# A change to a kernel

A Trainium2 kernel in Tile. Each change is traced through the code before it is run; then its result is given, and at the end why.

## The inputs

From the reference program:

~~~python
D_MODEL = 2048
BATCH = 1
SEQ = 256
DEPTH = 1
CTX_LEN = 256
GRID_W = 64
CHUNK = 128
EPS = 1e-6
ADA_CHUNKS = 6
R_HEADS = 8
R_DK = 64
R_DV = 128
R_QK = R_HEADS * R_DK
R_WIDTH = R_HEADS * R_DV
ROPE_BASE = 10000.0
M_HEADS = 4
M_DK = 128
M_DV = 256
M_QK = M_HEADS * M_DK
M_WIDTH = M_HEADS * M_DV
M_CONV = 3
M_N_GATES = 2 * 2 * M_HEADS
P_HEADS = 8
P_NKEYS = 128
P_EXPERTS = P_NKEYS * P_NKEYS
P_DQ = 256
P_TOPK = 16
P_BLOCK = 128
IN_SPLITS = (R_QK, R_QK, R_WIDTH, R_WIDTH, M_QK, M_QK, M_WIDTH, M_WIDTH, M_N_GATES, D_MODEL, D_MODEL)
IN_COLS = 2 * R_QK + 2 * R_WIDTH + 2 * M_QK + 2 * M_WIDTH + M_N_GATES + 2 * D_MODEL
N_MEM = 256
NEG = -1e30
POOL_WINDOWS = (2, 4, 8, 16)
POOL_GROUPS = 4
POOL_GW = D_MODEL // 8
POOL_W = POOL_GROUPS * POOL_GW
SWA_CONFIGS = ((128, 1), (512, 4), (2048, 16))
SWA_GROUPS = 3
SWA_HPG = 4
SWA_HEADS = SWA_GROUPS * SWA_HPG
HEAD_DIM = 128
SWA_QKV = SWA_HEADS * HEAD_DIM
SWA_OUT = SWA_HPG * HEAD_DIM
BLK = 128
GLA_HEADS = 4
def setup_inputs(seed=0):
    out = dict(first_inputs(seed))
    for name, value in second_inputs(seed + 1).items():
        if name != "x":
            out[name + "_2"] = value
    return out
def setup_inputs(seed=0):
    import zlib
    import numpy as np
    out = dict(_drawn_inputs(seed))
    spreads = {}
    factors = {}
    for name, (base, spread) in spreads.items():
        noise = np.random.default_rng([zlib.crc32(name.encode()), seed]).standard_normal(out[name].shape)
        drawn = base * np.exp(spread * noise) if base else spread * noise
        out[name] = jnp.asarray(drawn.astype(out[name].dtype))
    for name, factor in factors.items():
        out[name] = (out[name] * factor).astype(out[name].dtype)
    return out
~~~

## The kernel

This version passes the check below. Parts that the changes do not touch are left out, as marked.

~~~python
import math
from contextlib import ExitStack
import numpy as np
import concourse.bass as bass
import concourse.tile as tile
from concourse import mybir
from concourse.bass import MemoryType
F32 = mybir.dt.float32
F32R = mybir.dt.float32r
U32 = mybir.dt.uint32
AF = mybir.ActivationFunctionType
ALU = mybir.AluOpType
AX = mybir.AxisListType
P = 128
D = 2048
T = 256
KC = D // P
EPS = 1e-6
BIG = 1e30
R_H, R_DK, R_DV = 8, 64, 128
M_H, M_DK, M_DV = 4, 128, 256
P_H, P_NK, P_K = 8, 128, 16
NE = P_NK * P_NK
POOL_WINDOWS = (2, 4, 8, 16)
SWA_CONFIGS = ((128, 1), (512, 4), (2048, 16))
CHUNK = 64
WK = 2
WN = WK * 512
def _pack(parts):
    off, arrs, o = {}, [], 0
    for name, v in parts:
        v = np.ascontiguousarray(v, np.float32).reshape(P, -1)
        off[name] = (o, v.shape[1])
        o += v.shape[1]
        arrs.append(v)
    return np.concatenate(arrs, axis=1), off
def _constants():
# ... lines 38 to 56 left out
    same = (p[:, None] // CHUNK) == (p[None, :] // CHUNK)
    tribd = same & (p[:, None] <= p[None, :])
    base = [("ident", np.eye(P)), ("iota", np.tile(p, (P, 1))), ("iota16", np.tile(np.arange(16), (P, 1))),
# ... lines 60 to 83 left out
class Kern:
    def __init__(s, nc, tc, a, out, es):
        s.nc, s.tc, s.a, s.out, s.es = nc, tc, a, out, es
        s.side = iter(())
        s.uid = 0
    def pool(s, es, name, bufs, side="left", space=None):
        kw = dict(name=name, bufs=bufs)
        if space is not None:
            kw["space"] = space
        else:
            kw["side"] = side
            kw["reuse_waits"] = "tile"
        return es.enter_context(s.tc.tile_pool(**kw))
    def b(s):
        return s.pb.tile([P, 512], F32, name="b")
    def g(s):
        return s.pg.tile([P, 512], F32, name="g")
    def t2(s):
        return s.scr.tile([P, 512], F32, name="t2")
    def te(s):
        return s.scr.tile([P, 512], F32, name="te", bufs=4)
    def t2v(s):
        return s.scr.tile([P, 512], F32, name="t2")[:].rearrange("p (h i) -> p h i", h=4)
    def small(s, n, tag="sm", rows=P, dt=F32):
        return s.smp.tile([P, n], dt, name=tag)
    def row_bc(s, ap, off, n):
        return bass.AP(tensor=ap.tensor, offset=ap.offset + off, ap=[[0, P], [1, n]])
    def const(s, pool, key):
        arr, off = s.consts[key]
        t = pool.tile([P, arr.shape[1]], F32, name="c_" + key)
        s.nc.sync.dma_start(t[:], s.a["cst_" + key])
        return {k: t[:, o:o + n] for k, (o, n) in off.items()}
    def transpose(s, out, in_, k=P):
        s.nc.tensor.transpose(out, in_, s.ident[0:k, 0:k])
    def rstd(s, ss, n, cols):
        nc = s.nc
        r = s.small(cols, "rstd")
        nc.vector.tensor_scalar(r[:], ss, 1.0 / n if n else 1.0, EPS, op0=ALU.mult, op1=ALU.add)
        q = s.small(cols, "rstd")
        nc.scalar.sqrt(q[:], r[:])
        r2 = s.small(cols, "rstd2")
        nc.vector.reciprocal(r2[:], q[:])
        return r2
# ... lines 127 to 139 left out
    def wtile(s, src, n, lo_eng=None):
        nc = s.nc
        raw = s.stg.tile([P, WN], F32, name="raw", bufs=s.RAW)
        dst = raw[:, :n]
        if len(src.shape) == 3:
            dst = dst.rearrange("p (k n) -> p k n", k=src.shape[1])
        nc.sync.dma_start(dst, src)
        hi = s.stg.tile([P, WN], F32R, name="whi", bufs=s.HL)
        lo = s.stg.tile([P, WN], F32R, name="wlo", bufs=s.HL)
        nc.scalar.copy(hi[:, :n], raw[:, :n])
        (lo_eng or s.lo_eng()).tensor_sub(lo[:, :n], raw[:, :n], hi[:, :n].bitcast(F32))
        return hi, lo
    def lo_eng(s):
        s.uid += 1
        a, b = s.pool_share
        return s.nc.gpsimd if s.uid % b < a else s.nc.vector
    def gemm(s, xs, w, n0, nn, K, evac, k0=0):
# ... lines 157 to 159 left out
        for kk in range(ka, kb, WK):
            src = w[kk * P:(kk + WK) * P, n0:n0 + nn].rearrange("(k p) n -> p k n", p=P)
            hi, lo = s.wtile(src, WK * nn)
            for i, (xh, xl, c0, t) in enumerate(xs):
# ... lines 164 to 170 left out
                if kk + WK == kb:
                    evac(i, ps[i])
            next(s.side, None)
    def split(s, hi, lo, src):
        s.nc.scalar.copy(hi, src)
        s.nc.vector.tensor_sub(lo, src, hi.bitcast(F32))
    def tm_to_T(s, tm, hi, lo, c0, t, n=4):
        ps = s.b()
        for j in range(n):
            s.transpose(ps[:, j * P:(j + 1) * P], tm[:, j * P:(j + 1) * P])
        sl = slice(t * P, t * P + P)
        src = ps[:, :n * P].rearrange("p (c t) -> p c t", c=n)
        s.split(hi[:, c0:c0 + n, sl], lo[:, c0:c0 + n, sl], src)
    def tm_to_fm(s, tm, dst, n=4):
        ps = s.b()
        for j in range(n):
            s.transpose(ps[:, j * P:(j + 1) * P], tm[:, j * P:(j + 1) * P])
        s.nc.scalar.copy(dst, ps[:, :n * P].rearrange("p (c t) -> p c t", c=n))
    def sumsq(s, xt):
        ss = s.small(8, "ssn")
        s3 = ss[:].rearrange("p (t q) -> p t q", t=2)
        for t in range(2):
            for q in range(4):
                j = s.t2()
                s.nc.scalar.activation(j[:], xt[t][q // 2][:, (q % 2) * 512:(q % 2 + 1) * 512], AF.Square,
                                       accum_out=s3[:, t, q:q + 1])
        return s3
    def scale_rows(s, xt, ss):
        nc = s.nc
        for t in range(2):
            s1 = s.small(1, "ss1")
            nc.vector.tensor_reduce(s1[:], ss[:, t, :], AX.X, ALU.add)
            r = s.rstd(s1[:], D, 1)
            for q in range(4):
                v = xt[t][q // 2][:, (q % 2) * 512:(q % 2 + 1) * 512]
                nc.vector.tensor_scalar(v, v, r[:, 0:1], None, op0=ALU.mult)
# ... lines 207 to 223 left out
                        nc.vector.tensor_scalar(h[:, js], ps[:, js], A[:, c:c + 1], None, op0=ALU.mult)
                sl = slice(t * P, t * P + P)
                src = h[:, :n * P].rearrange("p (c t) -> p c t", c=n)
                s.split(hi[:, cc:cc + n, sl], lo[:, cc:cc + n, sl], src)
    def ada_first(s, c0, n, sh, sc):
        nc = s.nc
        ps = s.b()
        w = n * P
        hw = w // 2
        per = WN // (2 * w)
        for k in range(0, KC, per):
            raw = s.stg.tile([P, WN], F32, name="raw", bufs=s.RAW)
            r4 = raw[:].rearrange("p (b k n) -> p b k n", b=2, k=per)
            for b in range(2):
                src = s.a["w_ada"][k * P:(k + per) * P, b * D + c0 * P:b * D + c0 * P + w]
                nc.sync.dma_start(r4[:, b], src.rearrange("(k p) n -> p k n", p=P))
            for kk in range(per):
                for g in range(4):
                    nc.tensor.matmul(ps[32 * g:32 * g + 32, :hw], s.cs[:, k + kk, :],
                                     r4[:, g // 2, kk, (g % 2) * hw:(g % 2 + 1) * hw],
                                     start=(k + kk == 0), stop=(k + kk == KC - 1), tile_position=(0, 32 * g))
        rows = s.t2()
        nc.scalar.copy(rows[:, :hw], ps[:, :hw])
        pt = s.b()
        nq = hw // P
        for q in range(nq):
            s.transpose(pt[:, q * P:(q + 1) * P], rows[:, q * P:(q + 1) * P])
        p4 = pt[:, :nq * P].rearrange("p (q g r) -> p q g r", q=nq, g=4)
        for b, dst in ((0, sh), (1, sc)):
            bc = s.col["b_ada"][:, b * KC + c0:b * KC + c0 + n].rearrange("p (g q) -> p g q", g=2)
            for r in range(2):
                d = dst[:, r, c0:c0 + n].rearrange("p (g q) -> p g q", g=2)
                nc.vector.tensor_tensor(d, p4[:, :, 2 * b:2 * b + 2, r].rearrange("p q g -> p g q"), bc, op=ALU.add)
    def ada_rest(s):
        nc = s.nc
        cb = [s.s4(), s.s4()]
        for q in range(2):
            nc.sync.dma_start(cb[q], s.row_bc(s.a["c"], q * 1024, 1024))
            nc.scalar.activation(cb[q], cb[q], AF.Silu)
        part = s.keep.tile([P, 64, 2], F32, name="adapart")
        for n in range(64):
            for q in range(2):
                raw = s.stg.tile([P, WN], F32, name="raw", bufs=s.RAW)
                nc.sync.dma_start(raw[:, :1024], s.a["w_adaT"][n * P:(n + 1) * P, q * 1024:(q + 1) * 1024])
                nc.vector.scalar_tensor_tensor(raw[:, :1024], raw[:, :1024], 1.0, cb[q], op0=ALU.mult, op1=ALU.mult,
                                               accum_out=part[:, n, q:q + 1])
                if (n, q) != (63, 1):
                    yield
        s.ac = s.keep.tile([P, 64], F32, name="ac")
        nc.vector.tensor_tensor(s.ac[:], part[:, :, 0], part[:, :, 1], op=ALU.add)
        nc.vector.tensor_tensor(s.ac[:], s.ac[:], s.col["b_ada"][:, 32:96], op=ALU.add)
        yield
    def ada_row(s, j, n):
        nc = s.nc
        ps = s.b()
        for q in range(4):
            c = (j - 2) * KC + n * 4 + q
            nc.tensor.matmul(ps[:, q * P:(q + 1) * P], s.ac[:, c:c + 1].to_broadcast([P, P]), s.ident,
                             start=True, stop=True)
        gt = s.t2()
        nc.scalar.copy(gt[:], ps[:])
        return gt
    def build(s):
        nc, tc, a, es = s.nc, s.tc, s.a, s.es
        s.RAW, s.HL = 5, 3
        s.pool_share = (0, 1)
        s.consts = _constants()
        s.keep = s.pool(es, "keep", 1)
        s.smp = s.pool(es, "smp", 3)
        s.stg = s.pool(es, "stg", 2)
        s.scr = s.pool(es, "scr", 6)
        s.t1p = s.pool(es, "t1p", 1)
        s.pg = s.pool(es, "pg", 4, space=MemoryType.PSUM)
        s.pb = s.pool(es, "pb", 4, space=MemoryType.PSUM)
        s.dp = es.enter_context(tc.tile_pool(name="dramp", bufs=1, space=MemoryType.DRAM))
        cb = s.const(s.keep, "base")
        s.ident, s.iota, s.iota16 = cb["ident"], cb["iota"], cb["iota16"]
        s.posk = cb["posk"].rearrange("p (t d) -> p t d", t=2)
        colt = s.keep.tile([P, s.ncol], F32, name="colt")
        nc.sync.dma_start(colt[:], a["cols"])
        s.col = {k: colt[:, o:o + n] for k, (o, n) in s.coloff.items()}
        s.cs = s.keep.tile([P, KC, 32], F32, name="cs")
        nc.vector.memset(s.cs[:], 0.0)
        nc.scalar.activation(s.cs[:, :, 0:2], s.col["cc"].rearrange("p (k r) -> p k r", r=2), AF.Silu)
        s.x1d = s.dp.tile([2, P, D], F32, name="x1d")
        s.xfd = s.dp.tile([2, P, D], F32, name="xfd")
        s.gd = s.dp.tile([P, P_NK // 4, T, 4], F32, name="gd")
        s.block1()
        if s.stop == "x1":
            return s.dump(s.x1d)
        s.peer()
        if s.stop == "xf":
            return s.dump(s.xfd)
        s.block2()
    def dump(s, d):
        for t in range(2):
            s.nc.sync.dma_start(s.out[t * P:(t + 1) * P], d[t])
    def t1(s):
        return (s.t1p.tile([P, KC, T], F32R, name="T1h"), s.t1p.tile([P, KC, T], F32R, name="T1l"))
    def h3t(s):
        return (s.hp.tile([P, KC, T], F32R, name="Hh"), s.hp.tile([P, KC, T], F32R, name="Hl"))
    def t0(s):
        return (s.t0p.tile([P, KC, T], F32R, name="T0h"), s.t0p.tile([P, KC, T], F32R, name="T0l"))
    def block1(s):
        nc, a = s.nc, s.a
        es0 = ExitStack()
        s.s4p = s.pool(es0, "s4p", s.S4, side="right")
        est = ExitStack()
        s.t0p = s.pool(est, "t0p", 1, side="right")
        def load2(src):
            r = [[s.s4(), s.s4()] for _ in range(2)]
            for t in range(2):
                for q in range(2):
                    nc.sync.dma_start(r[t][q], src[t * P:(t + 1) * P, q * 1024:(q + 1) * 1024])
            return r
        xt, ct = load2(a["x"]), load2(a["ctx"])
        for v in (xt, ct):
            s.scale_rows(v, s.sumsq(v))
        sh = s.keep.tile([P, 2, KC], F32, name="shc")
        sc = s.keep.tile([P, 2, KC], F32, name="scc")
        hx, hc = s.t1(), s.t0()
        xs4 = [(h[0], h[1], 0, t) for h in (hx, hc) for t in range(2)]
        rk = [s.s4((2, 512)) for _ in range(2)]
        rv = [[s.s4() for _ in range(2)] for _ in range(2)]
        def first_cols(n, first):
            def ev(i, ps):
                q, t = divmod(i, 2)
                dst = rk[q][:, t, :] if n == 0 else rv[q][t][:, (n - 1) * 512:n * 512]
                if first:
                    nc.scalar.copy(dst, ps[:])
                else:
                    nc.vector.tensor_tensor(dst, ps[:], dst, op=ALU.add)
            return ev
        c0 = 0
        for n in (2, 2, 4, 4, 4):
            cs = slice(c0, c0 + n)
            s.ada_first(c0, n, sh, sc)
            for r, (v, h) in enumerate(((xt, hx), (ct, hc))):
                nc.vector.scalar_tensor_tensor(sc[:, r, cs], sc[:, r, cs], 1.0, s.col["norm1_g"][:, cs],
                                               op0=ALU.add, op1=ALU.mult)
                s.affine_T(v, sc[:, r], sh[:, r], h[0], h[1], c0, c0 + n)
            for b in range(3):
                s.gemm(xs4, a["w_a"], 512 * b, 512, n * P, first_cols(b, c0 == 0), k0=c0 * P)
            c0 += n
        merged = s.mixers1(xs4, rk, rv[0], rv[1], est)
        s.finish1(merged)
        s.est.close()
        es0.close()
    def s4(s, shape=(1024,), pool=None):
        n = int(np.prod(shape))
        t = (pool or s.s4p).tile([P, 1032], F32, name="s4")
        v = t[:, :n]
        if len(shape) == 2:
            v = v.rearrange("p (a b) -> p a b", a=shape[0])
        elif len(shape) == 3:
            v = v.rearrange("p (a b c) -> p a b c", a=shape[0], b=shape[1])
        return v
    def mixers1(s, xs4, rk, rv, crv, est):
        nc, a = s.nc, s.a
        V, G, ACT, PE = nc.vector, nc.gpsimd, nc.scalar, nc.tensor
        lg = s.keep.tile([P, 16], F32, name="lg")
        lgq = s.keep.tile([P, 8], F32, name="lgq")
# ... lines 386 to 391 left out
        kdec = s.keep.tile([P, 2, 8, 2], F32, name="kdec")
# ... lines 393 to 395 left out
        gbias = s.keep.tile([P, 16], F32, name="gbias")
# ... lines 397 to 403 left out
        def rotary(ps, t, cn, sn, out):
            p3 = ps.rearrange("p (h d) -> p h d", h=8)
            x, y = s.t2(), s.t2()
            x3 = x[:].rearrange("p (h d) -> p h d", h=8)
            y3 = y[:].rearrange("p (h d) -> p h d", h=8)
            V.tensor_tensor(x3, p3, rv3[cn][:, t, None, :].to_broadcast([P, 8, 64]), op=ALU.mult)
            V.tensor_tensor(y3[:, :, 0:32], p3[:, :, 32:64],
                            rv3[sn][:, t, None, 0:32].to_broadcast([P, 8, 32]), op=ALU.mult)
            V.tensor_tensor(y3[:, :, 32:64], p3[:, :, 0:32],
                            rv3[sn][:, t, None, 32:64].to_broadcast([P, 8, 32]), op=ALU.mult)
            for o in out:
                G.tensor_tensor(o, x3, y3, op=ALU.add)
        def conv(raw, cw0, dst, scale):
            for c in range(4):
                z = s.t2()
                zz = z[:, :T]
                w = wcv[:, cw0 + c, :]
                V.tensor_scalar(zz, raw[:, c, :], w[:, 1:2], None, op0=ALU.mult)
                V.scalar_tensor_tensor(zz[:, 1:], raw[:, c, :T - 1], w[:, 0:1], zz[:, 1:],
                                       op0=ALU.mult, op1=ALU.add)
                V.scalar_tensor_tensor(zz[:, :T - 1], raw[:, c, 1:], w[:, 2:3], zz[:, :T - 1],
                                       op0=ALU.mult, op1=ALU.add)
                if scale == 1.0:
                    ACT.activation(dst[:, c, :], zz, AF.Silu)
                else:
                    ACT.activation(z[:, T:], zz, AF.Silu)
                    G.tensor_scalar(dst[:, c, :], z[:, T:], scale, None, op0=ALU.mult)
        kT = s.s4((4, T))
        ckd = [s.s4((8, 2, 64)) for _ in range(2)]
        for t in range(2):
            k = s.t2()
            rotary(rk[0][:, t, :], t, "ck", "sk", [k[:].rearrange("p (h d) -> p h d", h=8)])
            s.tm_to_fm(k, kT[:, :, t * P:(t + 1) * P])
            p3 = rk[1][:, t, :].rearrange("p (h d) -> p h d", h=8)
            for d in range(2):
                V.scalar_tensor_tensor(ckd[t][:, :, d, :], p3, 0.125, kdec[:, t, :, d, None].to_broadcast([P, 8, 64]),
                                       op0=ALU.mult, op1=ALU.mult)
        Sr = s.s4((8, P))
        for hq in range(2):
            ps = s.b()
            for j in range(4):
                h = 4 * hq + j
                for t in range(2):
                    PE.matmul(ps[:, j * P:(j + 1) * P], ckd[t][:, h].rearrange("p d k -> p (d k)"),
                              crv[t][:, h * P:(h + 1) * P], start=(t == 0), stop=(t == 1))
            ACT.copy(Sr[:, 4 * hq:4 * hq + 4, :], ps[:].rearrange("p (h e) -> p h e", h=4))
        mkraw = [s.s4((4, T)), s.s4((4, T))]
        def ev_mk(i, ps):
            k = s.t2()
            ACT.copy(k[:], ps[:])
            s.tm_to_fm(k, mkraw[i // 2][:, :, (i % 2) * P:(i % 2 + 1) * P])
        s.gemm(xs4, a["w_a"], 1536, 512, D, ev_mk)
        mkT = s.s4((4, T))
        cmkT = s.s4((4, T))
        conv(mkraw[0], 4, mkT, M_DK ** -0.5)
        conv(mkraw[1], 4, cmkT, M_DK ** -0.5)
        cmk = s.s4((2, 512))
        for t in range(2):
            ps = s.b()
            for h in range(4):
                s.transpose(ps[:, h * P:(h + 1) * P], cmkT[:, h, t * P:(t + 1) * P])
            ACT.copy(cmk[:, t, :], ps[:])
        vp = [[s.s4((4, 257)) for _ in range(2)] for _ in range(2)]
        gts = [s.keep.tile([P, 2, 16], F32, name=f"gts{q}") for q in range(2)]
        for q in range(2):
            for t in range(2):
                V.memset(vp[q][t][:, :, 256:257], 1.0)
        def ev_mv(c0, nn):
            def f(i, ps):
                q, t = divmod(i, 2)
                c = c0
                while c < min(c0 + nn, 1024):
                    h = c // 256
                    e = min((h + 1) * 256, c0 + nn, 1024)
                    ACT.copy(vp[q][t][:, h, c - h * 256:e - h * 256], ps[:, c - c0:e - c0])
                    c = e
                if c0 + nn > 1024:
                    V.tensor_tensor(gts[q][:, t, :], ps[:, 1024 - c0:1040 - c0], gbias[:], op=ALU.add)
            return f
        for c0, nn in ((0, 512), (512, 264), (776, 264)):
            s.gemm(xs4, a["w_a"], 2048 + c0, nn, D, ev_mv(c0, nn))
        est.close()
        esx = ExitStack()
        s4x = s.pool(esx, "s4x", s.S4X, side="right")
        def sx(shape=(1024,)):
            return s.s4(shape, s4x)
# ... lines 490 to 499 left out
        ones4 = s.keep.tile([4, P], F32, name="ones4")
        V.memset(ones4[:], 1.0)
        sp = []
        for q in range(2):
            f = gts[q][:].rearrange("p t (d g h) -> p t d g h", d=2, g=2)[:, :, :, 1, :]
            spq = s.keep.tile([P, 2, 2, 4], F32, name=f"sp{q}")
# ... lines 506 to 509 left out
        def rows(q, d):
# ... lines 511 to 513 left out
            nB = s.rowp.tile([4, T], F32, name="nB")
# ... lines 515 to 518 left out
            u = s.rowp.tile([4, T], F32, name="u")
# ... lines 520 to 523 left out
            uc = s.keep.tile([P, 2, 4], F32, name=f"uc{q}{d}")
            ACT.copy(uc[:].rearrange("p t h -> p (t h)"), ps[:, 0:8])
            return nB, u, uc
        def bc4(col, name):
            dg = s.rowp.tile([4, 4], F32, name="dg")
            V.tensor_scalar(dg[:], s.ident[0:4, 0:4], col, None, op0=ALU.mult)
            ps = s.b()
            PE.matmul(ps[:, 0:4], ones4[:], dg[:], start=True, stop=True)
            r = s.keep.tile([P, 4], F32, name=name)
            ACT.copy(r[:], ps[:, 0:4])
            return r
        esr = ExitStack()
        s.rowp = s.pool(esr, "rowp", 2, side="right")
        Cst, mpc, mpb = [], [], []
        for d in range(2):
            nB, u, uc = rows(1, d)
            mc = s.rowp.tile([4, 1], F32, name="mc")
            V.tensor_reduce(mc[:], u[:], AX.X, ALU.max)
            V.tensor_scalar(mc[:], mc[:], 0.0, None, op0=ALU.max)
            mb = bc4(mc[:], f"mcb{d}")
            wc = s.small(8, "wc")
            V.tensor_tensor(wc[:].rearrange("p (t h) -> p t h", t=2), uc[:],
                            mb[:, None, :].to_broadcast([P, 2, 4]), op=ALU.subtract)
            wce = s.small(8, "wce")
            ACT.activation(wce[:], wc[:], AF.Exp)
            mp = s.keep.tile([4, 1], F32, name=f"mp{d}")
            e = T - 1 if d == 0 else 0
            V.tensor_tensor(mp[:], mc[:], nB[:, e:e + 1], op=ALU.subtract)
            mpc.append(mp)
            mpb.append(bc4(mp[:], f"mpb{d}"))
            kw = s.s4((2, 4, P))
            V.tensor_tensor(kw, cmk.rearrange("p t (h k) -> p t h k", h=4),
                            wce[:].rearrange("p (t h) -> p t h", t=2)[:, :, :, None].to_broadcast([P, 2, 4, P]),
                            op=ALU.mult)
            C = s.s4((4, 257))
            for h in range(4):
                ps = s.b()
                for t in range(2):
                    PE.matmul(ps[:, 0:257], kw[:, t, h, :], vp[1][t][:, h, :], start=(t == 0), stop=(t == 1))
                ACT.copy(C[:, h, :], ps[:, 0:257])
            Cst.append(C)
        s.side = s.ada_rest()
        xs2 = xs4[:2]
        qT = [sx((4, T)) for _ in range(2)]
        def ev_rq(i, ps):
            qd = sx((8, 2, 64))
            rotary(ps[:], i, "cq", "sq", [qd[:, :, 0, :], qd[:, :, 1, :]])
            qf = qd.rearrange("p h j k -> p (h j k)")
            for n in range(2):
                s.tm_to_fm(qf[:, n * 512:(n + 1) * 512], qT[n][:, :, i * P:(i + 1) * P])
        s.gemm(xs2, a["w_b"], 0, 512, D, ev_rq)
        mqraw = sx((4, T))
        def ev_mq(i, ps):
            k = s.t2()
            ACT.copy(k[:], ps[:])
            s.tm_to_fm(k, mqraw[:, :, i * P:(i + 1) * P])
        s.gemm(xs2, a["w_b"], 512, 512, D, ev_mq)
        arr, off = s.consts["ret"]
        rt = {}
        for nm, o2 in (("r1", 0), ("r2", 384)):
            o, n = off[nm]
            nc.sync.dma_start(at_t[1][:, o2:o2 + n], a["cst_ret"][:, o:o + n])
            rt[nm] = at_t[1][:, o2:o2 + n]
        yr = [s.s4() for _ in range(2)]
        for hq in range(2):
            py = [s.b() for _ in range(2)]
            for j in range(4):
                h = 4 * hq + j
                e1, e2 = s.t2(), s.t2()
                ACT.activation(e1[:, :384], rt["r1"], AF.Exp, scale=lg[:, h:h + 1])
                ACT.activation(e2[:, :384], rt["r2"], AF.Exp, scale=lg[:, 8 + h:9 + h])
                G.tensor_tensor(e1[:, :384], e1[:, :384], e2[:, :384], op=ALU.mult)
                G.tensor_tensor(e1[:, P:2 * P], e1[:, P:2 * P], s.ident, op=ALU.add)
                dq = s.t2()
                ACT.activation(dq[:, :T], rc["posq"], AF.Exp, scale=lgq[:, h:h + 1])
                G.tensor_tensor(dq[:, T:], qT[hq][:, j, :], dq[:, :T], op=ALU.mult)
                r0 = 64 * (h % 2)
                pa = s.b()
                pt = s.t2()
                for st in range(2):
                    PE.matmul(pa[:, st * T:(st + 1) * T], kT[r0:r0 + 64, h // 2, st * P:(st + 1) * P],
                              qT[hq][r0:r0 + 64, j, :], start=True, stop=True)
                    V.tensor_tensor(pt[:, st * T:(st + 1) * T], pa[:, st * T:(st + 1) * T],
                                    e1[:, P * (1 - st):P * (1 - st) + T], op=ALU.mult)
# ... lines 608 to 619 left out
        zr = s.rowp.tile([4, 1], F32, name="zr", bufs=1)
        V.memset(zr[:], 0.0)
        for d in range(2):
            nB, u, uc = rows(0, d)
            M = s.rowp.tile([4, T], F32, name=f"M{d}", bufs=1)
            rv_ = slice(None) if d == 0 else slice(None, None, -1)
            V.tensor_tensor_scan(M[:, rv_], zr[:].to_broadcast([4, T]), u[:, rv_], mpc[d][:], ALU.add, ALU.max)
            gr = s.rowp.tile([4, T], F32, name="gr", bufs=1)
# ... lines 628 to 632 left out
            gc = s.keep.tile([P, 2, 4], F32, name=f"gc{d}")
# ... lines 634 to 684 left out
        for t in range(2):
            s.head_norm(ym[t], ym[t], 4, 256)
        esr.close()
        esx.close()
        s.est = ExitStack()
        s.t0p = s.pool(s.est, "t0r", 1, side="right")
        yT = s.t0()
        for y, w0, c0, fn in ((yr, 1024, 0, AF.Silu), (ym, 2048, 8, AF.Sigmoid)):
            for n in range(2):
                def ev(i, ps, n=n, y=y, fn=fn, c0=c0):
                    z = s.te()
                    ACT.activation(z[:], ps[:], fn)
                    yf = y[i] if len(y[i].shape) == 2 else y[i].rearrange("p h e -> p (h e)")
                    V.tensor_tensor(z[:], z[:], yf[:, n * 512:(n + 1) * 512], op=ALU.mult)
                    s.tm_to_T(z, yT[0], yT[1], c0 + 4 * n, i)
                s.gemm(xs2, a["w_b"], w0 + 512 * n, 512, D, ev)
        acc = [[s.s4() for _ in range(2)] for _ in range(2)]
        for br, (w0, wo, c0) in enumerate(((3072, "w_ret_out", 0), (5120, "w_mlstm_out", 8))):
            for n in range(4):
                s.gated(xs2, a["w_b"], w0 + 512 * n, None, yT, c0, a[wo], 512 * n, 1024, acc, n, br == 0)
        for _ in s.side:
            pass
        merged = s.t1()
# ... lines 708 to 714 left out
        def ev_g(i, ps):
            z = s.te()
            if gbias is None:
                nc.scalar.activation(z[:], ps[:], AF.Sigmoid)
            else:
                nc.vector.tensor_tensor(z[:], ps[:], gbias[:], op=ALU.add)
                nc.scalar.activation(z[:], z[:], AF.Sigmoid)
            sig[i] = z
        def ev_o(i, ps):
            dst = acc[i][n // 2][:, (n % 2) * 512:(n % 2 + 1) * 512]
            if first:
                nc.vector.tensor_tensor(dst, ps[:], sig[i][:], op=ALU.mult)
            else:
                nc.vector.tensor_tensor(sig[i][:], ps[:], sig[i][:], op=ALU.mult)
                nc.vector.tensor_tensor(dst, dst, sig[i][:], op=ALU.add)
        s.gemm(xs2, wg, g0, 512, D, ev_g)
        s.gemm([(yT[0], yT[1], c0, 0), (yT[0], yT[1], c0, 1)], wo, n0, 512, K, ev_o)
    def head_norm(s, src, dst, H, n):
        nc = s.nc
        st = s.small(6 * H, "bst")
        mv = s.small(2 * H, "bmv")
        for h in range(H):
            nc.vector.bn_stats(st[:, 6 * h:6 * h + 6], src[:, h, :])
            nc.vector.bn_aggr(mv[:, 2 * h:2 * h + 2], st[:, 6 * h:6 * h + 6])
        m2 = mv[:].rearrange("p (h c) -> p h c", c=2)
        r = s.rstd(m2[:, :, 1], None, H)
        for h in range(H):
            nc.vector.tensor_scalar(dst[:, h, :], src[:, h, :], m2[:, h, 0:1], r[:, h:h + 1],
                                    op0=ALU.subtract, op1=ALU.mult)
    def finish1(s, merged):
        nc, a = s.nc, s.a
        x1 = [[s.s4() for _ in range(2)] for _ in range(2)]
        ss = s.keep.tile([P, 2, 4], F32, name="ss_x1")
        for n in range(4):
            gt = s.ada_row(2, n)
            def ev(i, ps, n=n, gt=gt):
                xb = s.t2()
                nc.sync.dma_start(xb[:], a["x"][i * P:(i + 1) * P, n * 512:(n + 1) * 512])
                z = s.t2()
                nc.vector.tensor_tensor(z[:], ps[:], gt[:], op=ALU.mult)
                dst = x1[i][n // 2][:, (n % 2) * 512:(n % 2 + 1) * 512]
                nc.gpsimd.tensor_tensor(dst, z[:], xb[:], op=ALU.add)
                nc.gpsimd.dma_start(s.x1d[i, :, n * 512:(n + 1) * 512], dst)
                nc.scalar.activation(z[:], dst, AF.Square, accum_out=ss[:, i, n:n + 1])
            s.gemm([(merged[0], merged[1], 0, 0), (merged[0], merged[1], 0, 1)], a["w_out"], 512 * n, 512, D, ev)
        A2 = s.keep.tile([P, KC], F32, name="A2")
        nc.vector.scalar_tensor_tensor(A2[:], s.ac[:, 2 * KC:3 * KC], 1.0, s.col["norm2_g"], op0=ALU.add, op1=ALU.mult)
        s.h2 = s.t1()
        s.scale_rows(x1, ss)
        s.affine_T(x1, A2, s.ac[:, KC:2 * KC], s.h2[0], s.h2[1])
    def peer(s):
        nc, a = s.nc, s.a
        V, G, ACT, PE = nc.vector, nc.gpsimd, nc.scalar, nc.tensor
        es = ExitStack()
        gsp = s.pool(es, "gsp", s.GS)
        def gs(shape):
            n = int(np.prod(shape))
            v = gsp.tile([P, 1024], F32, name="gs")[:, :n]
            if len(shape) == 2:
                v = v.rearrange("p (a b) -> p a b", a=shape[0])
            elif len(shape) == 3:
                v = v.rearrange("p (a b c) -> p a b c", a=shape[0], b=shape[1])
            return v
        h2 = s.h2
        xs2 = [(h2[0], h2[1], 0, 0), (h2[0], h2[1], 0, 1)]
        es_r = ExitStack()
        rp = s.pool(es_r, "rp", 1, side="right")
        s.pool_share = s.SHARE
        keys = [gs((8, P)) for _ in range(2)]
        for q in range(2):
            nc.sync.dma_start(keys[q], a["keysT"][:, q * 8:(q + 1) * 8, :])
        sv_ = [rp.tile([P, 8, 2, P_K], F32, name=f"sv{t}") for t in range(2)]
        si_ = [rp.tile([P, 8, 2, P_K], U32, name=f"si{t}") for t in range(2)]
        for n in range(4):
            qT = gs((4, T))
            def ev(i, ps, qT=qT):
                k = s.t2()
                ACT.copy(k[:], ps[:])
                s.tm_to_fm(k, qT[:, :, i * P:(i + 1) * P])
            s.gemm(xs2, a["peer_query"], 512 * n, 512, D, ev)
            for t in range(2):
                ps = s.b()
                for j in range(4):
                    hp = 4 * n + j
                    PE.matmul(ps[:, j * P:(j + 1) * P], qT[:, j, t * P:(t + 1) * P], keys[hp // 8][:, hp % 8, :],
                              start=True, stop=True)
                sc = s.t2()
                ACT.copy(sc[:], ps[:])
                for j in range(4):
                    h, p_ = divmod(4 * n + j, 2)
                    s.top16(sc[:, j * P:(j + 1) * P], sv_[t][:, h, p_, :], si_[t][:, h, p_, :])
        eT = [rp.tile([P, T], F32, name=f"eT{q}") for q in range(3)]
        for t in range(2):
            tsl = slice(t * P, (t + 1) * P)
            sv, si = sv_[t], si_[t]
            sif = rp.tile([P, 8, 2, P_K], F32, name="sif")
            V.tensor_copy(sif[:], si[:])
            bs = rp.tile([P, 8, P_K], F32, name="bs")
            bi = rp.tile([P, 8, P_K], U32, name="bi")
            for hh in range(2):
                cand = gs((4, 16, 16))
                hs = slice(4 * hh, 4 * hh + 4)
                G.tensor_tensor(cand, sv[:, hs, 0, :, None].to_broadcast([P, 4, 16, 16]),
                                sv[:, hs, 1, None, :].to_broadcast([P, 4, 16, 16]), op=ALU.add)
                for j in range(4):
                    s.top16(cand[:, j].rearrange("p a b -> p (a b)"), bs[:, 4 * hh + j, :], bi[:, 4 * hh + j, :])
            ab = []
            for q, (op, imm) in enumerate(((ALU.logical_shift_right, 4), (ALU.bitwise_and, 15))):
                u = rp.tile([P, P], U32, name="abu")
                V.tensor_scalar(u[:], bi[:].rearrange("p h k -> p (h k)"), imm, None, op0=op)
                f = rp.tile([P, P], F32, name=f"abf{q}")
                V.tensor_copy(f[:], u[:])
                ab.append(f)
            for q in range(2):
                idx = rp.tile([P, P], F32, name=f"idx{q}")
                for hh in range(2):
                    oh = gs((64, 16))
                    hs = slice(64 * hh, 64 * hh + 64)
                    V.tensor_tensor(oh, ab[q][:, hs, None].to_broadcast([P, 64, 16]),
                                    s.iota16[:, None, :].to_broadcast([P, 64, 16]), op=ALU.is_equal)
                    o4 = oh.rearrange("p (h k) a -> p h k a", h=4)
                    V.tensor_tensor(o4, o4, sif[:, 4 * hh:4 * hh + 4, q, None, :].to_broadcast([P, 4, 16, 16]),
                                    op=ALU.mult)
                    V.tensor_reduce(idx[:, hs], oh, AX.X, ALU.add)
                ps = s.b()
                s.transpose(ps[:, 0:P], idx[:])
                ACT.copy(eT[q][:, tsl], ps[:, 0:P])
            gx = rp.tile([P, 8, P_K], F32, name="gx")
            V.tensor_tensor(gx[:], bs[:], bs[:, :, 0:1].to_broadcast([P, 8, P_K]), op=ALU.subtract)
            ACT.activation(gx[:], gx[:], AF.Exp)
            den = s.small(8, "gden")
            V.tensor_reduce(den[:], gx[:], AX.X, ALU.add)
            rd = s.small(8, "grd")
            V.reciprocal(rd[:], den[:])
            V.tensor_tensor(gx[:], gx[:], rd[:, :, None].to_broadcast([P, 8, P_K]), op=ALU.mult)
            ps = s.b()
            s.transpose(ps[:, 0:P], gx[:].rearrange("p h k -> p (h k)"))
            ACT.copy(eT[2][:, tsl], ps[:, 0:P])
            for tg in range(4):
                gb = rp.tile([P, 32, 32, 4], F32, name="Gb", bufs=2)
                for t4 in range(8):
                    c = t * P + tg * 32 + t4 * 4
                    oj, oi = s.t2(), s.t2()
                    oj3 = oj[:].rearrange("p (t n) -> p t n", t=4)
                    oi3 = oi[:].rearrange("p (t n) -> p t n", t=4)
                    it = s.iota[:, None, :].to_broadcast([P, 4, P])
                    V.tensor_tensor(oj3, it, eT[1][:, c:c + 4, None].to_broadcast([P, 4, P]), op=ALU.is_equal)
                    if t4 % 2:
                        for q in range(4):
                            V.tensor_scalar(oi3[:, q, :], s.iota, eT[0][:, c + q:c + q + 1],
                                            eT[2][:, c + q:c + q + 1], op0=ALU.is_equal, op1=ALU.mult)
                    else:
                        V.tensor_tensor(oi3, it, eT[0][:, c:c + 4, None].to_broadcast([P, 4, P]), op=ALU.is_equal)
                        for q in range(4):
                            ACT.activation(oi3[:, q, :], oi3[:, q, :], AF.Copy, scale=eT[2][:, c + q:c + q + 1])
                    ps = s.b()
                    for q in range(4):
                        PE.matmul(ps[:, q * P:(q + 1) * P], oj3[:, q, :], oi3[:, q, :], start=True, stop=True)
                    ACT.copy(gb[:, :, t4 * 4:t4 * 4 + 4, :],
                             ps[:].rearrange("p (t i r) -> p i t r", t=4, r=4))
                for q in range(2):
                    iq = slice(16 * q, 16 * q + 16)
                    nc.sync.dma_start(s.gd[:, iq, t * P + tg * 32:t * P + tg * 32 + 32, :], gb[:, iq])
        es_r.close()
        NG = NE // 512
        gS = [None] * NG
        def S_group(g):
            gS[g] = gs((4, T))
            def ev(i, ps):
                z = s.te()
                ACT.activation(z[:], ps[:], AF.Gelu)
                pt = s.g()
                for c in range(4):
                    s.transpose(pt[:, c * P:(c + 1) * P], z[:, c * P:(c + 1) * P])
                ACT.copy(gS[g][:, :, i * P:(i + 1) * P], pt[:].rearrange("p (c t) -> p c t", c=4))
            s.gemm(xs2, a["downT"], 512 * g, 512, D, ev)
        es_c = ExitStack()
        cp = s.pool(es_c, "cp", 4, side="right")
        acc = [[None, None], [None, None]]
        mem = None
        def coef(g):
            gr = cp.tile([P, T, 4], F32, name="gr", bufs=2)
            nc.sync.dma_start(gr[:], s.gd[:, g])
            G.tensor_tensor(gS[g], gS[g], gr[:].rearrange("p t c -> p c t"), op=ALU.mult)
            ch = cp.tile([P, 4, T], F32R, name="ch")
            cl = cp.tile([P, 4, T], F32R, name="cl")
            s.split(ch[:], cl[:], gS[g])
            return ch, cl
        def up(sc, cf):
            for hf in range(2):
                ps = [[s.b() for _ in range(2)] for _ in range(2)]
                UK = WN // 1024
                for c2 in range(16 // UK):
                    e0 = (16 * sc + UK * c2) * P
                    src = a["peer_up"][e0:e0 + UK * P, hf * 1024:(hf + 1) * 1024].rearrange("(k p) n -> p k n", p=P)
                    hi, lo = s.wtile(src, WN)
                    for t in range(2):
                        for k in range(UK):
                            c = UK * c2 + k
# ... lines 914 to 921 left out
                        if c2 == 16 // UK - 1:
                            if acc[t][hf] is None:
                                acc[t][hf] = gs((1024,))
                                for n in range(2):
                                    ACT.copy(acc[t][hf][:, n * 512:(n + 1) * 512], ps[t][n][:])
# ... lines 927 to 931 left out
        for sc in range(NG // 4):
            while nxt < min(NG, 4 * sc + s.LOOK):
                S_group(nxt)
                nxt += 1
                if nxt == s.LOOK:
                    s.pool_share = (0, 1)
            if nxt == NG and mem is None:
                mem = [[gs((1024,)) for _ in range(2)] for _ in range(2)]
                for t in range(2):
                    for q in range(2):
# ... lines 942 to 945 left out
            up(sc, [coef(4 * sc + q) for q in range(4)])
        es_c.close()
        s.es_h = ExitStack()
        s.hp = s.pool(s.es_h, "hp", 1, side="right")
        ss = s.keep.tile([P, 2, 4], F32, name="ss_x2")
        for n in range(4):
# ... lines 952 to 959 left out
        ss2 = s.keep.tile([P, 2, 4], F32, name="ss_xf")
# ... lines 961 to 973 left out
        s.affine_T(acc, s.col["g_pre"], None, s.h3[0], s.h3[1])
        es.close()
    def top16(s, x, vals, idx):
        nc = s.nc
        n = x.shape[1]
        w = s.t2()
        nc.vector.max(vals[:, 0:8], x)
        nc.vector.max_index(idx[:, 0:8], vals[:, 0:8], x)
        nc.vector.match_replace(w[:, :n], vals[:, 0:8], x, -3.0e38)
        nc.vector.max(vals[:, 8:16], w[:, :n])
        nc.vector.max_index(idx[:, 8:16], vals[:, 8:16], w[:, :n])
    def block2(s):
        nc, a = s.nc, s.a
        V, G, ACT, PE = nc.vector, nc.gpsimd, nc.scalar, nc.tensor
        es = ExitStack()
        s.s4p = s.pool(es, "s4q", s.S4B)
        s.t3p = s.pool(es, "t3p", 4)
        h3 = s.h3
        xs2 = [(h3[0], h3[1], 0, 0), (h3[0], h3[1], 0, 1)]
        W = a["w_in_2"]
        scale = P ** -0.5
        kmT, vm = s.s4((4, T)), s.s4((2, 512))
        def ev_k(i, ps):
            k = s.t2()
            ACT.copy(k[:], ps[:])
            s.tm_to_fm(k, kmT[:, :, i * P:(i + 1) * P])
# ... lines 1000 to 1003 left out
        def proj(n0, dst, fn=None):
            def ev(i, ps):
                if fn is None:
                    ACT.copy(dst(i), ps[:])
                else:
                    ACT.activation(dst(i), ps[:], fn)
            s.gemm(xs2, W, n0, 512, D, ev)
        def proj_T(n0, dst):
            def ev(i, ps):
                k = s.t2()
                ACT.copy(k[:], ps[:])
                s.tm_to_fm(k, dst[:, :, i * P:(i + 1) * P])
            s.gemm(xs2, W, n0, 512, D, ev)
# ... lines 1017 to 1020 left out
        for t in range(2):
# ... lines 1022 to 1024 left out
            for j in range(4):
                pq = s.b()
                PE.matmul(pq[:, :T], mqT[:, j, t * P:(t + 1) * P], kmT[:, j, :], start=True, stop=True)
                S = s.t2()
# ... lines 1029 to 1054 left out
        for t in range(2):
# ... lines 1056 to 1058 left out
            for j in range(4):
# ... lines 1060 to 1062 left out
                S = s.t3("t3s")
# ... lines 1064 to 1136 left out
        def ev_cg(c0, nn):
            def f(i, ps):
                e = min(nn, 1024 - c0)
                ACT.activation(cg[i][:, c0:c0 + e], ps[:, :e], AF.Silu)
                if e < nn:
                    lr = s.small(16, "lr")
                    V.tensor_copy(lr[:], ps[:, e:nn])
                    pp = s.b()
                    s.transpose(pp[0:16, 0:P], lr[:])
                    ACT.copy(lrT[0:16, i * P:(i + 1) * P], pp[0:16, 0:P])
            return f
# ... lines 1148 to 1244 left out
        for step, (br, wo, c0, K) in enumerate(((0, "w_br_pool_2", 0, 1024), (1, "w_br_swa_2", 8, 512),
# ... lines 1246 to 1250 left out
            for n in range(4):
                gb = s.t2()
                nc.sync.dma_start(gb[:], s.row_bc(a["b_merge_2"], br * 2048 + n * 512, 512))
                s.gated(xs2, W, 11280 + br * 2048 + n * 512, gb, yT, c0, a[wo], 512 * n, K, acc, n, step == 0)
        merged = s.h3t()
        for n in range(4):
# ... lines 1257 to 1260 left out
        ss = s.keep.tile([P, 2, 4], F32, name="ss_y")
# ... lines 1262 to 1264 left out
        for n in range(4):
            gp = s.t2()
            nc.sync.dma_start(gp[:], s.row_bc(a["g_post_2"], n * 512, 512))
            def ev(i, ps, n=n, gp=gp):
                z = s.t2()
                ACT.activation(z[:], ps[:], AF.Square, accum_out=ss[:, i, n:n + 1])
                V.tensor_tensor(y[i][n // 2][:, (n % 2) * 512:(n % 2 + 1) * 512], ps[:], gp[:], op=ALU.mult)
            s.gemm([(merged[0], merged[1], 0, 0), (merged[0], merged[1], 0, 1)], a["w_out_2"], 512 * n, 512, D, ev)
        for i in range(2):
            s1 = s.small(1, "ss1")
            V.tensor_reduce(s1[:], ss[:, i, :], AX.X, ALU.add)
            r = s.rstd(s1[:], D, 1)
            for n in range(4):
                sl = slice((n % 2) * 512, (n % 2 + 1) * 512)
                v, x_ = y[i][n // 2][:, sl], xf[i][n // 2][:, sl]
                if n < 3:
                    V.scalar_tensor_tensor(v, v, r[:, 0:1], x_, op0=ALU.mult, op1=ALU.add)
                else:
                    ACT.activation(v, v, AF.Copy, scale=r[:, 0:1])
                    G.tensor_tensor(v, v, x_, op=ALU.add)
                (nc.sync, nc.scalar)[n % 2].dma_start(s.out[i * P:(i + 1) * P, n * 512:(n + 1) * 512], v)
        es.close()
        s.es_h.close()
    def t3(s, name):
        return s.t3p.tile([P, 768], F32, name="t3")
    def softmax(s, S, rden):
        nc = s.nc
        m = s.small(1, "smx")
        nc.vector.tensor_reduce(m[:], S, AX.X, ALU.max, negate=True)
        d = s.small(1, "smd")
        nc.scalar.activation(S, S, AF.Exp, bias=m[:, 0:1], accum_out=d[:])
        nc.vector.reciprocal(rden, d[:])
Kern.S4 = 14
Kern.S4X = 7
Kern.S4B = 14
Kern.GS = 14
Kern.LOOK = 10
Kern.SHARE = (1, 1)
def _arrays(inputs):
    f = {k: np.asarray(v) for k, v in inputs.items()}
    def col(v):
        return np.ascontiguousarray(v.reshape(-1, P).T)
    w = f["w_in"][0]
    o = np.cumsum([0, 512, 512, 1024, 1024, 512, 512, 1024, 1024, 16, 2048, 2048])
    rq, rk, rv, rg, mq, mk, mv, mo, mg, gr, gm = (w[:, o[i]:o[i + 1]] for i in range(11))
    parts = [("b_ada", col(f["b_ada"][0])), ("norm1_g", col(f["norm1_g"][0])), ("norm2_g", col(f["norm2_g"][0])),
             ("g_mem", col(f["g_mem_2"][0])), ("g_pre", col(f["g_pre_2"][0])),
             ("m_conv", f["m_conv"][0].reshape(3, 8, P).transpose(2, 1, 0).reshape(P, 24)),
             ("cc", np.stack([f["c"][0].reshape(KC, P).T, f["c_ctx"].reshape(KC, P).T], axis=-1).reshape(P, 2 * KC))]
    cols, coloff = _pack(parts)
    arrays = {
        "x": f["x"][0], "ctx": f["ctx"][0], "mem_2": f["mem_2"][0], "cols": cols,
        "w_ada": f["w_ada"][0][:, :2 * D], "w_adaT": f["w_ada"][0][:, 2 * D:].T, "c": f["c"][0],
        "w_a": np.concatenate([rk, rv, mk, mv, mg], axis=1),
        "w_b": np.concatenate([rq, mq, rg, mo, gr, gm], axis=1),
        "ret_decay": f["ret_decay"][0].reshape(16), "m_gate_bias": f["m_gate_bias"][0].reshape(16),
        "w_ret_out": f["w_ret_out"][0], "w_mlstm_out": f["w_mlstm_out"][0], "w_out": f["w_out"][0],
        "peer_query": f["peer_query"][0],
        "keysT": f["peer_keys"][0].reshape(16, P, P).transpose(2, 0, 1),
        "downT": f["peer_down"][0].T, "peer_up": f["peer_up"][0], "final_g": f["final_g"],
        "w_in_2": f["w_in_2"][0], "b_merge_2": f["b_merge_2"][0].reshape(-1), "w_pool_2": f["w_pool_2"][0],
        "pool_scale_2": f["pool_scale_2"][0], "w_alpha_2": f["w_alpha_2"][0], "b_alpha_2": f["b_alpha_2"][0],
        "g_gla_2": f["g_gla_2"][0], "w_mem_kv": f["w_mem_kv_2"][0],
        "w_br_pool_2": f["w_br_pool_2"][0], "w_br_swa_2": f["w_br_swa_2"][0], "w_br_gla_2": f["w_br_gla_2"][0],
        "w_br_mem_2": f["w_br_mem_2"][0], "w_out_2": f["w_out_2"][0], "g_post_2": f["g_post_2"][0],
    }
    consts = _constants()
    for k, (arr, _) in consts.items():
        arrays["cst_" + k] = arr
    return {k: np.ascontiguousarray(v) for k, v in arrays.items()}, coloff, cols.shape[1]
def build(nc, tc, aps, out, coloff, ncol, stop=None):
    with ExitStack() as es:
        k = Kern(nc, tc, aps, out, es)
        k.coloff, k.ncol, k.stop = coloff, ncol, stop
        k.build()
def kernel(**inputs):
    import concourse.bacc as _bacc
    from concourse.bass_utils import run_bass_kernel_spmd as _run
    arrays, coloff, ncol = _arrays(inputs)
    nc = _bacc.Bacc("TRN2", target_bir_lowering=False, num_devices=1)
    aps = {k: nc.dram_tensor(f"in_{k}_dram", v.shape, mybir.dt.from_np(v.dtype), kind="ExternalInput").ap()
           for k, v in arrays.items()}
    out = nc.dram_tensor("out_0_dram", (T, D), F32, kind="ExternalOutput").ap()
    with tile.TileContext(nc) as tc:
        build(nc, tc, aps, out, coloff, ncol)
    r = _run(nc, [{f"in_{k}_dram": v for k, v in arrays.items()}], core_ids=[0])
    return r.results[0]["out_0_dram"].reshape(1, T, D)
~~~

## The check

Each version is built for the chip and then run in the instruction-level simulator with its race detector on. The run must end, and the outputs must be finite and agree with the reference within bounds. A version can fail by a data race, a semaphore race, a deadlock, NaN or inf, wrong values, a read of memory that it has not written, or a refusal by the build. The simulator fills memory that was never written with NaN and refuses most reads of bytes that still belong to an earlier tile. Tile gives a tile its slot at its first write; tiles of one tag take their slots in the order in which the code first writes them, while other ready work may be reordered; a deadlock over slots is found when the kernel is built.

## Change 1, to the kernel above

~~~diff
--- before.py
+++ after.py
@@ -256,7 +256,7 @@
                 nc.vector.tensor_tensor(d, p4[:, :, 2 * b:2 * b + 2, r].rearrange("p q g -> p g q"), bc, op=ALU.add)
     def ada_rest(s):
         nc = s.nc
-        cb = [s.s4(), s.s4()]
+        cb = [s.cbp.tile([P, 1024], F32, name=f"cb{q}")[:] for q in range(2)]
         for q in range(2):
             nc.sync.dma_start(cb[q], s.row_bc(s.a["c"], q * 1024, 1024))
             nc.scalar.activation(cb[q], cb[q], AF.Silu)
@@ -327,6 +327,7 @@
     def block1(s):
         nc, a = s.nc, s.a
         es0 = ExitStack()
+        s.cbp = s.pool(es0, "cbp", 1, side="right")
         s.s4p = s.pool(es0, "s4p", s.S4, side="right")
         est = ExitStack()
         s.t0p = s.pool(est, "t0p", 1, side="right")
@@ -447,6 +448,7 @@
                     PE.matmul(ps[:, j * P:(j + 1) * P], ckd[t][:, h].rearrange("p d k -> p (d k)"),
                               crv[t][:, h * P:(h + 1) * P], start=(t == 0), stop=(t == 1))
             ACT.copy(Sr[:, 4 * hq:4 * hq + 4, :], ps[:].rearrange("p (h e) -> p h e", h=4))
+        s.side = s.ada_rest()
         mkraw = [s.s4((4, T)), s.s4((4, T))]
         def ev_mk(i, ps):
             k = s.t2()
@@ -562,7 +564,6 @@
                     PE.matmul(ps[:, 0:257], kw[:, t, h, :], vp[1][t][:, h, :], start=(t == 0), stop=(t == 1))
                 ACT.copy(C[:, h, :], ps[:, 0:257])
             Cst.append(C)
-        s.side = s.ada_rest()
         xs2 = xs4[:2]
         qT = [sx((4, T)) for _ in range(2)]
         def ev_rq(i, ps):
@@ -780,13 +781,15 @@
         es_r = ExitStack()
         rp = s.pool(es_r, "rp", 1, side="right")
         s.pool_share = s.SHARE
-        keys = [gs((8, P)) for _ in range(2)]
+        es_q = ExitStack()
+        rq = s.pool(es_q, "rq", 2, side="right")
+        keys = [rq.tile([P, 8, P], F32, name="keys") for _ in range(2)]
         for q in range(2):
-            nc.sync.dma_start(keys[q], a["keysT"][:, q * 8:(q + 1) * 8, :])
+            nc.sync.dma_start(keys[q][:], a["keysT"][:, q * 8:(q + 1) * 8, :])
         sv_ = [rp.tile([P, 8, 2, P_K], F32, name=f"sv{t}") for t in range(2)]
         si_ = [rp.tile([P, 8, 2, P_K], U32, name=f"si{t}") for t in range(2)]
         for n in range(4):
-            qT = gs((4, T))
+            qT = rq.tile([P, 4, T], F32, name="qT")
             def ev(i, ps, qT=qT):
                 k = s.t2()
                 ACT.copy(k[:], ps[:])
@@ -803,6 +806,8 @@
                 for j in range(4):
                     h, p_ = divmod(4 * n + j, 2)
                     s.top16(sc[:, j * P:(j + 1) * P], sv_[t][:, h, p_, :], si_[t][:, h, p_, :])
+        es_q.close()
+        rg = s.pool(es_q, "rg", 2, side="right")
         eT = [rp.tile([P, T], F32, name=f"eT{q}") for q in range(3)]
         for t in range(2):
             tsl = slice(t * P, (t + 1) * P)
@@ -812,7 +817,7 @@
             bs = rp.tile([P, 8, P_K], F32, name="bs")
             bi = rp.tile([P, 8, P_K], U32, name="bi")
             for hh in range(2):
-                cand = gs((4, 16, 16))
+                cand = rp.tile([P, 4, 16, 16], F32, name="co", bufs=2)[:]
                 hs = slice(4 * hh, 4 * hh + 4)
                 G.tensor_tensor(cand, sv[:, hs, 0, :, None].to_broadcast([P, 4, 16, 16]),
                                 sv[:, hs, 1, None, :].to_broadcast([P, 4, 16, 16]), op=ALU.add)
@@ -828,7 +833,7 @@
             for q in range(2):
                 idx = rp.tile([P, P], F32, name=f"idx{q}")
                 for hh in range(2):
-                    oh = gs((64, 16))
+                    oh = rp.tile([P, 64, 16], F32, name="co", bufs=2)[:]
                     hs = slice(64 * hh, 64 * hh + 64)
                     V.tensor_tensor(oh, ab[q][:, hs, None].to_broadcast([P, 64, 16]),
                                     s.iota16[:, None, :].to_broadcast([P, 64, 16]), op=ALU.is_equal)
@@ -851,7 +856,7 @@
             s.transpose(ps[:, 0:P], gx[:].rearrange("p h k -> p (h k)"))
             ACT.copy(eT[2][:, tsl], ps[:, 0:P])
             for tg in range(4):
-                gb = rp.tile([P, 32, 32, 4], F32, name="Gb", bufs=2)
+                gb = rg.tile([P, 32, 32, 4], F32, name="Gb")
                 for t4 in range(8):
                     c = t * P + tg * 32 + t4 * 4
                     oj, oi = s.t2(), s.t2()
@@ -875,6 +880,7 @@
                 for q in range(2):
                     iq = slice(16 * q, 16 * q + 16)
                     nc.sync.dma_start(s.gd[:, iq, t * P + tg * 32:t * P + tg * 32 + 32, :], gb[:, iq])
+        es_q.close()
         es_r.close()
         NG = NE // 512
         gS = [None] * NG
@@ -1297,8 +1303,8 @@
 Kern.S4 = 14
 Kern.S4X = 7
 Kern.S4B = 14
-Kern.GS = 14
-Kern.LOOK = 10
+Kern.GS = 12
+Kern.LOOK = 8
 Kern.SHARE = (1, 1)
 def _arrays(inputs):
     f = {k: np.asarray(v) for k, v in inputs.items()}
~~~

### Trace

1. The diff, in order.
   - `ada_rest`: `cb` moves from two `s4` slots to tags `cb0` and `cb1` of a new pool `cbp`, 4096 bytes each.
   - `block1`: `cbp` (bufs 1, right side) opens in `es0` before `s4p`.
   - `mixers1`: `s.side = s.ada_rest()` moves from after the `Cst` loop to before `mkraw`.
   - `peer`: `keys` and `qT` move from `gs` to pool `rq` (bufs 2 per tag). `es_q` closes after the query loop and is reused for pool `rg`.
   - `peer`: `cand` and `oh` move to tag `co` (bufs 2) in `rp`, and `Gb` moves to `rg` (bufs 2). The second `es_q.close()` comes before `es_r.close()`.
   - `GS` goes 14 to 12, and `LOOK` 10 to 8.

2. Generator start. Does anything read what `ada_rest` makes before it exists? The body starts at the first `next(s.side, None)`, now in `s.gemm(xs4, a["w_a"], 1536, ...)`. It needs `s.cbp`, opened in `block1`; `s.keep`; `s.stg`; and `s.a["c"]`, an input. Each `cb[q]` is written by the DMA over all 1024 columns, then by the in-place Silu, then read by `scalar_tensor_tensor`. `s.ac` also reads `s.col["b_ada"]`, loaded in `build`. The new names are all written before they are read.

3. Generator end. The counts are 64*2 = 128 raw trips, with a yield after 127 of them and one more after `s.ac`. Each `gemm` over D advances it 8 times. First trip: n=0, q=0, `part[:, 0, 0:1]`. Middle: n=32, q=0. Last: n=63, q=1 skips its yield and goes on to the two adds. `for _ in s.side: pass` drains the rest before `finish1`, where `ada_row` and `A2` read `s.ac`. All 128 `part` cells are written before the sum.

4. Can the earlier start block on slots? Each trip takes one of 5 `raw` slots, fills it by DMA, and frees it after one Vector instruction, which depends only on `cb` and that DMA. It holds no `raw` while asking for another. In `s4`, two long-lived tiles have gone while 14 slots stay, so that tag's demand only falls. The generator no longer touches `s4p`, so placing its start among the `mkraw` and `mkT` allocations does not disturb that tag's order.

5. Pool nesting. Right side in `block1`: `cbp`, `s4p`, `t0p`; later `s4x` and `rowp`, or `t0r`. Closes run `est`, then `esr`, `esx`, `s.est`, then `es0`, which pops `s4p` and then `cbp`. The stack order holds. In `peer`: `rp`, `rq`; `rq` closes; `rg` opens; `rg` closes; `rp` closes. An `ExitStack` can be entered again after `close()`, because closing only empties it.

6. Space in `peer`, routing phase, per partition.
   - Before: `gsp` 14*4096 = 57344. `rp` without `Gb` is sv 2048 + si 2048 + eT 3072 + sif 1024 + bs 512 + bi 512 + abu 512 + abf 1024 + idx 1024 + gx 512 = 12288, and `Gb` is 32768. The sum is 102400.
   - After: `gsp` 49152, `rp` 12288 + `co` 8192 = 20480, `rg` 2*16384 = 32768. The sum is 102400 again.
   - Query phase: 49152 + 20480 + `rq` 16384 = 86016.
   - The peak is unchanged.

7. Space in `block1`. The Trainium skill gives about 208 KiB usable. Fixed pools: `stg` (5+3+3)*4096 = 45056, `scr` 12288+8192 = 20480, `t1p` 32768, together 98304. The routing peak of the passing code is 98304+102400 = 200704, so `keep` plus `smp` is at most 12288. The phase with `t0p`: 98304 + 8192 + 14*4128 (57792) + 32768 = 197056; with 12288 it is 209344, which fits with about 3,500 to spare.

8. The phase with `s4x` and `rowp`: 98304 + 8192 + 57792 + 7*4128 (28896) = 193184; with the upper bound 12288 it is 205472, leaving about 7,400. Printed `rowp` tags: nB 2048, u 2048, M0 and M1 2048, gr 1024, plus dg, mc and zr about 160, so 7328. That fits, but `rows` and the lines around it are partly left out and may hold more tags. The printed `keep` tiles (cs 2048, colt 864, ident and iota 1024, adapart 512, ones4 512, and small ones) suggest that 12288 is a loose bound. The total cannot be closed; this stays a risk.

9. `rq` rotation. `keys` has two tiles in two slots. Its reads `keys[hp // 8][:, hp % 8, :]` give [128,128], with hp from 0 to 15. `qT` has four tiles in two slots: n=2 waits for the matmul reads of n=0, which depend on nothing from n=2. `ev` writes all 256 token columns through `tm_to_fm` before the matmuls. `keysT[:, q*8:(q+1)*8, :]` matches [128,8,128].

10. `co` rotation. Both shapes are 1024 elements, so one slot size of 4096 serves. For t=0: cand, cand, then four `oh`. `cand` dies after `top16`, each `oh` after its reduce, and only one is needed at a time. `[:]` yields access patterns, so `cand[:, j].rearrange` and `oh.rearrange` act on the same forms as before. GpSimd touches only SBUF operands there.

11. `Gb` in `rg` lies over bytes formerly `keys` and `qT`. Is anything still reading them? Their last readers are the query-loop matmuls. The pool carries `reuse_waits = "tile"`, and Tile orders the first write of a new tile behind the former tile's accessors. Nothing after `es_q.close()` names `keys` or the old `qT`.

12. `gs` with 12 slots.
    - sc=0: S_group 0..7 takes 8, then `up` takes 4 `acc`, giving 12 without waiting.
    - sc=1: gS 4..7, acc 4 and new 8..11 give 12. A middle trip, sc=3, has the same count.
    - sc=6: min(32, 32) makes nxt 32, with gS 24..31 and acc giving 12, and then `mem` asks for 4 more.
    Is that a cycle? `coef(24..27)` needs no `gs` slot, only `gr`, `ch` and `cl`, freed by `up(5)`. After its splits gS 24..27 die and give exactly 4. Before the change the demand was 16 against 14, so `mem` waited in the same manner for 2. `up(6)` adds into existing `acc`. At sc=7, 28..31 die. The lines filling `mem` are partly left out, but `coef` reads only `gS` and `s.gd`, so no printed line makes it wait on `mem`.

13. `pool_share` flips at nxt == 8, which the sc=0 loop reaches exactly; it only picks between GpSimd and Vector for SBUF subtracts, legal on both.

14. Weighing. No wrong value, unwritten read or unordered access appears. The riskiest access is the `mem` tiles' first write at sc=6, closed by `s.split(ch[:], cl[:], gS[g])` releasing four slots. The residual doubt is the 8192 bytes of `cbp` beside `s4x` and `rowp`, which would be a build refusal. The forecast is a pass.

Verdict before the run: it passes the check (chance of passing: 84 in 100).

### Result

The version passed the check.

## Why change 1 passed

A near version deadlocked:

~~~text
DeadlockException: Deadlock detected!
Tile s4_3253 (needed by I-3254, InstTensorTensor from kernel.py::556) is waiting for a slot of tag 's4' (without tag= or offset=, a tile's tag is its name) of pool 's4p' (bufs=14); all of that tag's slots are held by s4_1849, s4_1851, s4_1884, s4_1941, s4_1942, s4_200, s4_201, s4_2214, s4_2264, s4_2277, s4_2278, s4_2279, s4_2280, s4_3200.
Tile te_4858 (needed by I-4859, InstActivation from kernel.py::696) is waiting for a slot of tag 'te' (without tag= or offset=, a tile's tag is its name) of pool 'scr' (bufs=4); all of that tag's slots are held by te_4478, te_4494, te_4668, te_4684.
[cut]
~~~

From that version to this one:

~~~diff
--- before.py
+++ after.py
@@ -257,5 +257,5 @@
     def ada_rest(s):
         nc = s.nc
-        cb = [s.s4(), s.s4()]
+        cb = [s.cbp.tile([P, 1024], F32, name=f"cb{q}")[:] for q in range(2)]
         for q in range(2):
             nc.sync.dma_start(cb[q], s.row_bc(s.a["c"], q * 1024, 1024))
@@ -328,4 +328,5 @@
         nc, a = s.nc, s.a
         es0 = ExitStack()
+        s.cbp = s.pool(es0, "cbp", 1, side="right")
         s.s4p = s.pool(es0, "s4p", s.S4, side="right")
         est = ExitStack()
~~~

The tight place is tag `s4`, with 14 slots, while `s.side = s.ada_rest()` starts before `mkraw`. From then until its last trip the generator keeps both `cb` tiles.

In the near version these came from `[s.s4(), s.s4()]`. The message stops at the `InstTensorTensor` that first writes `kw`, with all 14 slots held. Printed tiles still needed at d=1 number 13: `rv` 2, `kT`, `Sr`, `mkT`, `cmk`, `vp` 4, `cb` 2 and the first `C`. The fourteenth likely comes from left-out lines. `kw` frees none of these before it is written. `cb` waits for generator trips that are advanced only by later `gemm` calls, and the blocked `te` shows those calls stuck too. The tile names are matched by count, not by the message.

`s.cbp.tile([P, 1024], F32, name=f"cb{q}")[:]` removes two holders. At the same point 12 are held and `kw` makes 13. Writing that `kw` is the last printed read of `cmk`, whose slot is then free, so the second `C` again makes 13, which fits in 14. `s.cbp = s.pool(es0, "cbp", 1, side="right")` keeps them allocated past the final drain of `s.side`. In the kernel before the change, `ada_rest` started after the `Cst` loop, when `kw`, `cmk` and `vp[1]` were finished with.

The deciding rule, from the message, is that a tile waits while every slot of its tag is held.

On a chip. No chip run of this version is shown, and a pass in the simulator leaves that open.

The trace in hindsight. The forecast was right. Step 4 decided it: `cb` leaves `s4p`, so the early start adds nothing to that tag. It did not count the tag's live tiles at `kw`, so it missed that 13 of the 14 slots are needed there with `cb` outside and that two more would deadlock. Step 14 instead named the `mem` tiles as riskiest.

Step 8 rested on left-out lines that might hold more `rowp` or `keep` tiles, and step 12 on left-out lines that fill `mem`. The pass settles that the space fits and that 12 `gs` slots build without a cycle.

To carry over. When a generator that holds tiles across many calls is started earlier, count the live tiles of its tag at every allocation between the new start and the old one. If the peak exceeds `bufs`, check whether the holders can be released without the blocked tile.
